# A change to a kernel

A Trainium2 kernel in Tile. Each change is traced through the code before it is run; then its result is given, and at the end why.

## The inputs

From the reference program:

~~~python
D_MODEL = 1024
BATCH = 1
SEQ = 256
DEPTH = 1
N_META = 16
DN_HEADS = 4
DN_HEAD_DIM = 128
DN_WIDTH = DN_HEADS * DN_HEAD_DIM
DN_CONV = 4
DN_CHUNK = 64
SB_HEADS = 8
SB_HEAD_DIM = 64
SB_WIDTH = SB_HEADS * SB_HEAD_DIM
SB_BLOCK = 128
N_BRANCH = 2
IN_COLS = 4 * DN_WIDTH + 2 * DN_HEADS + 3 * SB_WIDTH + N_BRANCH * D_MODEL
SPLIT_POINTS = [3 * DN_WIDTH, 4 * DN_WIDTH, 4 * DN_WIDTH + DN_HEADS, 4 * DN_WIDTH + 2 * DN_HEADS,
                4 * DN_WIDTH + 2 * DN_HEADS + 3 * SB_WIDTH]
COL_DN_V0 = 2 * DN_WIDTH
COL_SB_V0 = 4 * DN_WIDTH + 2 * DN_HEADS + 2 * SB_WIDTH
N_GROUPS = 4
EXPERTS_PER_GROUP = 8
TOP_K_IN_GROUP = 2
EXPERT_FF = 256
DEEPNORM_ALPHA = (2.0 * DEPTH) ** 0.25
DEEPNORM_BETA = (8.0 * DEPTH) ** -0.25
LN_EPS = 1e-5
RMS_EPS = 1e-6
kernel_name = "hybrid_gdn_stickbreak_hiermoe_block"
~~~

The reference program's inputs, by name, type and shape:

~~~text
x: float32 [1, 256, 1024]
meta_tokens: float32 [16, 1024]
ln_emb_g: float32 [1024]
ln_emb_b: float32 [1024]
w_in: float32 [1, 1024, 5640]
b_gate: float32 [1, 2, 1024]
dn_conv_w: float32 [1, 4, 1536]
dn_a_log: float32 [1, 4]
dn_dt_bias: float32 [1, 4]
dn_norm_g: float32 [1, 128]
w_branch_dn: float32 [1, 512, 1024]
w_branch_sb: float32 [1, 512, 1024]
w_out: float32 [1, 1024, 1024]
ln1_g: float32 [1, 1024]
ln1_b: float32 [1, 1024]
router_group_w: float32 [1, 1024, 4]
router_group_b: float32 [1, 4]
router_expert_w: float32 [1, 4, 1024, 8]
router_expert_b: float32 [1, 4, 8]
expert_w_gate: float32 [1, 4, 8, 1024, 256]
expert_w_up: float32 [1, 4, 8, 1024, 256]
expert_w_down: float32 [1, 4, 8, 256, 1024]
ln2_g: float32 [1, 1024]
ln2_b: float32 [1, 1024]
~~~

## The kernel

This version passes the check below. Parts that the changes do not touch are left out, as marked.

~~~python
from contextlib import ExitStack
import concourse.bass as bass
import concourse.tile as tile
from concourse import mybir
from concourse._compat import with_exitstack
F32 = mybir.dt.float32
F32R = mybir.dt.float32r
BF16 = mybir.dt.bfloat16
I32 = mybir.dt.int32
U32 = mybir.dt.uint32
AF = mybir.ActivationFunctionType
ALU = mybir.AluOpType
AX = mybir.AxisListType
PSUM = bass.MemoryType.PSUM
P = 128
D = 1024
KT = 8
NM = 16
NT = 256
L = NM + NT
HD = 4
HS = 8
NG = 4
EG = 8
NE = NG * EG
FF = 256
CAP = 64
QC = 32
NSLOT = 2 * NT
GU_EX, DN_EX = 4, 3
# ... lines 31 to 37 stand in the diff
POOL_ADD = ()
RT_AT = 2
XR_AT = (0, 6)
NW2 = 13
LN_EPS = 1e-5
RMS_EPS = 1e-6
ALPHA = 2.0 ** 0.25
NEG = -1.0e30
def f32(ap):
    return ap.bitcast(F32)
def bc(ap, shape):
    return ap.broadcast_to(shape)
def weave(fill, *chains):
    done = [0.0] * len(chains)
    live = [True] * len(chains)
    for _ in fill:
        for i, (g, n) in enumerate(chains):
            done[i] += n
            while live[i] and done[i] >= 1.0:
                done[i] -= 1.0
                live[i] = next(g, "end") != "end"
def drain(g):
    for _ in g:
        pass
@with_exitstack
def block_kernel(ctx: ExitStack, tc: tile.TileContext, io, out, dbg=None):
    nc = tc.nc
    V, A, G, T, S = nc.vector, nc.scalar, nc.gpsimd, nc.tensor, nc.sync
    ctx.enter_context(tc.manual_schedule(engines={mybir.EngineType.Pool}))
    A.preload_act_table_set("silu_and_others")
    const = ctx.enter_context(tc.tile_pool(name="const", bufs=1))
    psp_cm = tc.tile_pool(name="psp", bufs=1, space=PSUM)
    psp = psp_cm.__enter__()
    PB = {"acc": 2, "gd": 3, "sb": 3}
    def ps(tag, name):
        return psp.tile([P, 512], F32, tag=tag, bufs=PB[tag], name=name)
    def v4(t):
        return t.rearrange("p (h t) -> p h t", h=HD)
    late_cm = tc.tile_pool(name="late", bufs=1)
    lt = ctx.enter_context(late_cm)
    rg = ctx.enter_context(tc.tile_pool(name="rg", bufs=1, reuse_waits="tile"))
    br_cm = tc.tile_pool(name="br", bufs=1)
    br = br_cm.__enter__()
    ht_cm = tc.tile_pool(name="ht", bufs=1)
    ht = ht_cm.__enter__()
    pools = {"hx": ctx.enter_context(tc.tile_pool(name="hx", bufs=1, side="right", reuse_waits="tile"))}
    glp = ctx.enter_context(tc.tile_pool(name="glp", bufs=1, side="right", reuse_waits="tile"))
    x0_cm = tc.tile_pool(name="x0", bufs=1)
    x0 = x0_cm.__enter__()
    hx = pools["hx"].tile([P, 2048], F32, name="h1", tag="rd", bufs=1).rearrange("p (t d) -> p t d", t=2)
    xt = [hx[:, t, :] for t in range(2)]
    xm = x0.tile([NM, D], F32, name="xm")
    rows = x0.tile([P, P], F32, name="rows")
    S.dma_start(xm, io["meta_tokens"])
    S.dma_start(xt[0], io["x"][:P, :])
    A.dma_start(rows[0:8, :], io["ln_emb_g"].rearrange("(r p) -> r p", p=P))
    S.dma_start(xt[1], io["x"][P:, :])
    A.dma_start(rows[8:16, :], io["ln_emb_b"].rearrange("(r p) -> r p", p=P))
    A.dma_start(rows[16:64, :], io["dn_conv_w"].rearrange("j (r p) -> (j r) p", p=P))
    A.dma_start(rows[64:80, :], io["b_gate"].rearrange("j (r p) -> (j r) p", p=P))
    A.dma_start(rows[80:81, :], io["dn_norm_g"].rearrange("(r p) -> r p", p=P))
# ... lines 99 to 105 left out
    wba = ht.tile([P, KT, 8], F32, name="wba")
    alog = ht.tile([P, HD], F32, name="alog")
    dtb = ht.tile([P, HD], F32, name="dtb")
# ... lines 109 to 149 left out
    for i in range(5):
        T.matmul(ps("acc", f"warm{i}"), warm[:, :P], warm, start=True, stop=True)
    xstat = {}
    for i, xa, n in ((2, xm, NM), (0, xt[0], P), (1, xt[1], P)):
        xstat[i] = norm_stats(xa, n, f"e{i}")
    for i, xa, n in ((2, xm, NM), (0, xt[0], P), (1, xt[1], P)):
        mv, r = xstat[i]
        V.tensor_scalar(xa[:n], xa[:n], mv[:n, 0:1], r[:n], op0=ALU.subtract, op1=ALU.mult)
    ptr = ps("gd", "ptr")
    T.transpose(ptr[:, :NROW], rows[:NROW, :], ident[:NROW, :NROW])
    cols = ht.tile([P, NROW], F32, name="cols")
    A.copy(cols, ptr[:, :NROW])
    gcol = lambda k: cols[:, k:k + 1]
    bcol = lambda k: cols[:, 8 + k:9 + k]
    ccol = lambda j, r: cols[:, 16 + 12 * j + r:17 + 12 * j + r]
    bgcol = lambda r: cols[:, 64 + r:65 + r]
    ngcol = cols[:, 80:81]
    hTh = ht.tile([P, KT, L], F32R, name="hTh")
    hTl = ht.tile([P, KT, L], F32R, name="hTl")
    for k in range(KT):
        pt = ps("gd" if k % 2 else "sb", f"pt{k}")
        for xa, n, c0 in ((xt[0], P, NM), (xm, NM, 0), (xt[1], P, NM + P)):
            T.transpose(pt[:, c0:c0 + n], xa[:n, k * P:(k + 1) * P], ident[:n, :n])
        hf = x0.tile([P, L], F32, name=f"hf{k}", tag="hf", bufs=3)
        if k % 4:
            A.activation(hf, pt[:, :L], AF.Identity, bias=bcol(k), scale=gcol(k))
            V.tensor_copy(hTh[:, k, :], hf)
        else:
            V.tensor_scalar(hf, pt[:, :L], gcol(k), bcol(k), op0=ALU.mult, op1=ALU.add)
            A.copy(hTh[:, k, :], hf)
        V.tensor_sub(hTl[:, k, :], hf, f32(hTh[:, k, :]))
    x0_cm.__exit__(None, None, None)
    gs_cm = tc.tile_pool(name="gs", bufs=1, reuse_waits="tile")
    mx = gs_cm.__enter__()
    wring = []
    def load_split(src, name, pool=None, bufs=WB, sub=None):
        a, b = src.shape[1:]
        wring.append(name)
        raw = lt.tile([P, 1024], F32, name=f"wr_{name}", tag=f"wr{len(wring) % WR}").rearrange("p (a b) -> p a b", a=a)
        both = (pool or rg).tile([P, 2048], F32R, name=f"ws_{name}", tag="rd", bufs=bufs)
        wh, wl = (both[:, i * 1024:(i + 1) * 1024].rearrange("p (a b) -> p a b", a=a) for i in range(2))
        S.dma_start(raw, src)
        A.copy(wh, raw)
        (sub or V).tensor_sub(wl, raw, f32(wh))
        return wh, wl
    def mm3(pt, lh, ll, rh, rl, first, last):
        T.matmul(pt, lh, rh, start=first, stop=False)
        T.matmul(pt, lh, rl, start=False, stop=False)
        T.matmul(pt, ll, rh, start=False, stop=last)
    w_in = io["w_in"].rearrange("(k p) c -> p k c", p=P)
    todo, split = [], []
    def columns(c0, n, n0, use):
        todo.extend((c0 + j * P, n0, use, j) for j in range(n // P))
    def project(n):
        for _ in range(n):
            i = project.i
            while len(split) < min(i + WB, len(todo)):
                c = todo[len(split)][0]
                split.append(load_split(w_in[:, :, c:c + P], f"in{c}", sub=V if len(split) in DVE_SUB else G))
            c, n0, use, j = todo[i]
            wh, wl = split[i]
# ... lines 211 to 222 stand in the diff
    idb = const.tile([P, P], BF16, name="idb")
    ltb = const.tile([P, P], BF16, name="ltb")
    negu = ht.tile([P, P], BF16, name="negu")
    negm = ht.tile([P, P], BF16, name="negm")
    off = {b: ht.tile([P, P], F32, name=f"off{b}") for b in (4, 8, 16, 32, 64, 128)}
    n2 = ht.tile([P, P], F32, name="n2")
    def masks():
        G.memset(hsel, 1.0)
        G.affine_select(hsel, hsel, pattern=[[-16, HD]], compare_op=ALU.is_ge, fill=0.0, base=0, channel_multiplier=1)
        G.affine_select(hsel, hsel, pattern=[[16, HD]], compare_op=ALU.is_ge, fill=0.0, base=15, channel_multiplier=-1)
        yield
        G.tensor_sub(lt_, le, ident)
        G.tensor_copy(ltb, lt_)
        G.tensor_sub(ltm, lem, ident[:64, :64])
        yield
        G.tensor_copy(idb, ident)
        G.tensor_scalar(negu, gt, NEG, None, op0=ALU.mult)
        yield
        G.tensor_scalar(negm, gt, 1.0, -NEG, op0=ALU.subtract, op1=ALU.mult)
        yield
        for b, m in off.items():
            v, o = (t.rearrange("p (r c j) -> p r c j", c=2, j=b // 2) for t in (m, ones))
            G.affine_select(v, o, pattern=[[b, P // b], [256, 2], [0, b // 2]], compare_op=ALU.is_ge, fill=0.0, base=b // 2 - 1 - 256, channel_multiplier=-1)
            if b < P:
                G.affine_select(v, v, pattern=[[-b, P // b], [0, 2], [0, b // 2]], compare_op=ALU.is_ge, fill=0.0, base=0, channel_multiplier=1)
            yield
        G.memset(n2, -1.0)
        same(n2, 2, P)
        G.affine_select(n2, n2, pattern=[[-1, P]], compare_op=ALU.not_equal, fill=1.0, base=0, channel_multiplier=1)
        yield
    qkv = mx.tile([P, 12, L], F32, name="qkv")
    qT = lambda h: qkv[:, h, :]
    kT = lambda h: qkv[:, 4 + h, :]
    vT = lambda h: qkv[:, 8 + h, :]
    def conv_use(r):
        def use(pt, j):
            y = qkv[:, r + j, :]
            A.activation(y, pt[:, :L], AF.Identity, scale=ccol(3, r + j))
            for s in (1, 2, 3):
                V.scalar_tensor_tensor(y[:, s:], pt[:, :L - s], ccol(3 - s, r + j), y[:, s:], op0=ALU.mult, op1=ALU.add)
            A.activation(y, y, AF.Silu)
        return use
    zT = mx.tile([P, 4, NT], F32, name="zT")
    def z_use(pt, j):
        A.activation(zT[:, j, :], pt[:, NM:L], AF.Sigmoid)
        V.scalar_tensor_tensor(zT[:, j, :], pt[:, NM:L], ngcol, zT[:, j, :], op0=ALU.mult, op1=ALU.mult)
    odT = [br.tile([P, HD, NT], F32R, name=f"od{n}") for n in "hl"]
    sqT = mx.tile([P, 4, NT], F32, name="sqT")
    skT = mx.tile([P, 4, L], F32, name="skT")
    sv = [mx.tile([P, 512], F32, name=f"sv{i}") for i in range(2)]
    svm = [mx.tile([64, 512], F32, name=f"svm{i}") for i in range(2)]
    for t in svm:
        V.memset(t, 0.0)
    osT = [br.tile([P, 4, NT], F32R, name=f"os{n}") for n in "hl"]
    N0, N1 = NM + P, NM + 2 * P
    wms = [mx.tile([P, 64], F32, name=f"wm{i}") for i in range(4)]
    for w in wms:
        V.memset(w, 0.0)
    def sq_use(pt, j):
        A.copy(sqT[:, j, :], pt[:, NM:L])
    def sk_use(pt, j):
        A.copy(skT[:, j, :], pt[:, :L])
    def sv_use(pt, j):
        t = mx.tile([P, L], F32, name=f"svT{j}", tag="svT", bufs=2)
        A.copy(t, pt[:, :L])
        svt.append(t)
    svt = []
    def sv_turn():
        for j in range(4):
            while len(svt) <= j:
                yield
            yield
            t, pt2 = svt[j], ps("sb", f"psv{j}")
            for i, (n, c0) in enumerate(((P, NM), (P, NM + P), (NM, 0))):
                T.transpose(pt2[:n, i * P:(i + 1) * P], t[:, c0:c0 + n], ident)
            cs = slice(j * P, (j + 1) * P)
            for i in range(2):
                A.copy(sv[i][:, cs], pt2[:, i * P:(i + 1) * P])
                A.copy(svm[i][32 * i:32 * i + NM, cs], pt2[:NM, 2 * P:3 * P])
            yield
    gate = br.tile([P, 16, NT], F32, name="gate")
    def gate_use(pt, j):
        A.activation(gate[:, j, :], pt[:, NM:L], AF.Sigmoid, bias=bgcol(j))
    columns(512, 512, 0, conv_use(4))
    columns(2056, 512, NM, sq_use)
    columns(2568, 512, 0, sk_use)
    columns(0, 512, 0, conv_use(0))
    columns(1024, 512, 0, conv_use(8))
    columns(3080, 512, 0, sv_use)
# ... lines 312 to 339 stand in the diff
        T.transpose(pbt[:64, 16:24], baT[:, :64], ident[:8, :8])
        pb2 = pbt[:, :16].rearrange("p (c e) -> p c e", c=2)
        V.tensor_copy(bb[:, :8].rearrange("p (c h) -> p c h", c=2), pb2[:, :, :4])
        V.tensor_add(aa[:, :8].rearrange("p (c h) -> p c h", c=2), pb2[:, :, 4:], bc(dtb[:, None, :], [P, 2, HD]))
        V.tensor_copy(jm[:, 0, :], pbt[:64, 16:20])
        V.tensor_add(jm[:, 1, :], pbt[:64, 20:24], dtb[:64])
        V.tensor_mul(jm, jm, bc(hsel[:, None, :], [64, 2, HD]))
        V.tensor_reduce(bb[:64, 8:9], jm[:, 0, :], axis=AX.X, op=ALU.add)
        V.tensor_reduce(aa[:64, 8:9], jm[:, 1, :], axis=AX.X, op=ALU.add)
    gg = mx.tile([P, 9], F32, name="gg")
    beta = mx.tile([P, 9], F32, name="beta")
    dec = mx.tile([P, 3, 8], F32, name="dec")
    decm = mx.tile([64, 1], F32, name="decm")
    nedec = mx.tile([P, 8], F32, name="nedec")
    edec = lambda c: dec[:, 0, 4 * c:4 * c + 4]
# ... lines 355 to 363 stand in the diff
        V.tensor_copy(xin[:, 2, :8].rearrange("p (c h) -> p c h", c=2), bc(alog[:, None, :], [P, 2, HD]))
        V.memset(xin[64:, 2, 8:9], 0.0)
        je = mx.tile([64, HD], F32, name="je")
        V.tensor_mul(je, alog[:64], hsel)
        V.tensor_reduce(xin[:64, 2, 8:9], je, axis=AX.X, op=ALU.add)
        A.activation(xin, xin, AF.Exp)
        u, eal = xin[:, 1, :], xin[:, 2, :]
        V.tensor_scalar_add(beta, xin[:, 0, :], 1.0)
        V.reciprocal(beta, beta)
        zz = mx.tile([P, 9], F32, name="zz")
        V.tensor_scalar_add(zz, u, 2.0)
        V.reciprocal(zz, zz)
        V.tensor_mul(zz, zz, u)
        z2 = mx.tile([P, 9], F32, name="z2")
        V.tensor_mul(z2, zz, zz)
        poly = mx.tile([P, 9], F32, name="poly")
        V.tensor_scalar_mul(poly, z2, 1.0 / 17.0)
        for d in (15, 13, 11, 9, 7, 5, 3):
            V.scalar_tensor_tensor(poly, poly, 1.0 / d, z2, op0=ALU.add, op1=ALU.mult)
        V.scalar_tensor_tensor(poly, poly, 1.0, zz, op0=ALU.add, op1=ALU.mult)
        V.tensor_scalar_mul(poly, poly, 2.0)
        V.scalar_tensor_tensor(poly, aa, 0.0, poly, op0=ALU.max, op1=ALU.add)
        V.scalar_tensor_tensor(gg, poly, -1.0, eal, op0=ALU.mult, op1=ALU.mult)
        for _ in range(9):
            yield
        pdc = ps("gd", "pdc")
        T.matmul(pdc[:, 0:8], le, gg[:, :8], start=True, stop=True)
        T.matmul(pdc[:, 8:16], gt, gg[:, :8], start=True, stop=True)
        T.matmul(pdc[:, 16:24], ones, gg[:, :8], start=True, stop=True)
        T.matmul(pdc[:64, 24:25], gtm, gg[:64, 8:9], start=True, stop=True)
        A.activation(dec.rearrange("p a b -> p (a b)"), pdc[:, :24], AF.Exp)
        A.activation(decm, pdc[:64, 24:25], AF.Exp)
        V.tensor_scalar_mul(nedec, dec[:, 0, :], -1.0)
        yield
    def invert(n, nh, mtf, name, box, tag):
        bufs = 1 if n == 64 else 2
        def pst(nm):
            return ps(tag, f"{nm}{name}")[:n, :nh * n].rearrange("p (h t) -> p h t", h=nh)
        def level(b):
            mb = mx.tile([n, nh, n], F32R, name=f"mb{b}{name}", tag=f"mb{n}", bufs=2 * bufs)
            G.tensor_tensor(mb, mtf, bc(off[b][:n, None, :n], [n, nh, n]), op=ALU.mult)
            return mb
        pT = mx.tile([n, nh, n], F32R, name=f"pT{name}", tag=f"pT{n}", bufs=bufs)
        pN = mx.tile([n, nh, n], F32R, name=f"pN{name}", tag=f"pN{n}", bufs=bufs)
        V.tensor_mul(pT, mtf, bc(n2[:n, None, :n], [n, nh, n]))
        mb = level(4)
        yield
# ... lines 411 to 414 left out
        A.copy(pN, p0)
        yield
        b, top = 4, 16 if n == 64 else P
        while b <= top:
# ... lines 419 to 423 left out
            A.copy(xo, px)
# ... lines 425 to 440 left out
        V.tensor_sub(xo, bc(ident[:n, None, :n], [n, nh, n]), pe_)
# ... lines 442 to 447 left out
        box.append(tT)
# ... lines 449 to 451 left out
        return mx.tile([P, P], F32, name="junk", tag="junk", bufs=2)
    def meta(box):
        kTm = mx.tile([P, 64], F32, name="kTm")
        vTm = mx.tile([P, 64], F32, name="vTm")
        V.tensor_copy(kTm.rearrange("p (h t) -> p h t", h=HD), qkv[:, 4:8, :NM])
        yield
        pk = ps("sb", "pkm")
# ... lines 459 to 464 left out
        sm = mx.tile([64, 1], F32, name="sm")
        V.reciprocal(sm, ssm)
        V.tensor_mul(sm, sm, beta[:64, 8:9])
        vscm = mx.tile([64, P], F32, name="vscm")
        coefm = mx.tile([64, 1], F32, name="coefm")
        V.tensor_mul(coefm, sm, decm)
        coef4 = mx.tile([64, HD], F32, name="coef4")
        V.tensor_scalar(coef4, hsel, coefm, None, op0=ALU.mult)
        kdm = mx.tile([64, HD, P], F32, name="kdm")
        for h in range(HD):
            A.activation(kdm[:, h, :], pk[:64, :P], AF.Copy, scale=coef4[:, h:h + 1])
        yield
        am = mx.tile([64, 64], F32, name="am")
        V.tensor_scalar(am, gtm, gg[:64, 8:9], None, op0=ALU.mult)
        yield
        pd = ps("sb", "pdm")
        T.matmul(pd[:64, :64], am, lem, start=True, stop=True)
        T.matmul(pd[:64, 64:128], kTm, kTm, start=True, stop=True)
        em = mx.tile([64, 64], F32, name="em")
        A.activation(em, pd[:64, :64], AF.Exp)
        V.tensor_mul(em, em, ltm)
        mtfm = mx.tile([64, 1, 64], F32, name="mtfm")
        V.scalar_tensor_tensor(mtfm[:, 0, :], pd[:64, 64:128], sm, em, op0=ALU.mult, op1=ALU.mult)
        V.tensor_add(mtfm[:, 0, :], mtfm[:, 0, :], ident[:64, :64])
        yield
        inv = []
        yield from invert(64, 1, mtfm, "m", inv, "sb")
        while not v_there:
            yield "idle"
        V.tensor_copy(vTm.rearrange("p (h t) -> p h t", h=HD), qkv[:, 8:12, :NM])
        yield
        pv = ps("sb", "pvm")
        T.transpose(pv[:64, P:2 * P], vTm, ident)
        A.activation(vscm, pv[:64, P:2 * P], AF.Copy, scale=vsm)
        yield
        T.matmul(pv[:64, :P], inv[0][:, 0, :], vscm, start=True, stop=True)
        vpm = mx.tile([64, P], F32, name="vpm")
        A.copy(vpm, pv[:64, :P])
        yield
        pS = ps("sb", "pSm")
        for h in range(HD):
            T.matmul(pS[:, h * P:(h + 1) * P], kdm[:, h, :], vpm, start=True, stop=True)
        St = mx.tile([P, HD, P], F32, name="St0", tag="St", bufs=2)
        A.copy(St.rearrange("p h t -> p (h t)"), pS)
        box.append(St)
        yield
# ... lines 511 to 517 stand in the diff
        pD = v4(ps(tag, f"pD{c}"))
        for h in range(HD):
            T.matmul(pD[:, h, :], Aall[:, h, :], le, start=True, stop=False)
# ... lines 521 to 527 stand in the diff
        for h in range(HD):
            T.transpose(pk[:, h, :], kT(h)[:, tok], ident)
        ssk = mx.tile([P, HD], F32, name=f"ssk{c}")
        for h in range(HD):
            A.activation(junk(), pk[:, h, :], AF.Square, accum_out=ssk[:, h:h + 1])
        kd = None
        if c == 0:
            kd = mx.tile([P, HD, P], F32, name=f"kd{c}")
            V.tensor_mul(kd, pk, bc(esuf(c)[:, :, None], [P, HD, P]))
        V.tensor_scalar_add(ssk, ssk, RMS_EPS)
        s = mx.tile([P, HD], F32, name=f"s{c}")
        V.reciprocal(s, ssk[:, :HD])
        V.tensor_mul(s, s, beta[:, 4 * c:4 * c + 4])
        vs = mx.tile([P, HD], F32, name=f"vs{c}")
        G.tensor_tensor(vs, ssk[:, :HD], half[:, :HD], op=ALU.pow)
        yield
        pG = v4(ps(tag, f"pG{c}"))
        for h in range(HD):
            T.matmul(pG[:, h, :], kT(h)[:, tok], kT(h)[:, tok], start=True, stop=True)
        mtf = mx.tile([P, HD, P], F32, name=f"mtf{c}", tag="mtf", bufs=2)
        for h in range(HD):
            V.scalar_tensor_tensor(mtf[:, h, :], pG[:, h, :], s[:, h:h + 1], Es[:, h, :], op0=ALU.mult, op1=ALU.mult)
        V.tensor_add(mtf, mtf, bc(ident[:, None, :], [P, HD, P]))
        yield
        inv = []
        yield from invert(P, HD, mtf, f"c{c}", inv, tag)
        while not v_there:
            yield "idle"
        pq = v4(ps(tag, f"pq{c}"))
        for h in range(HD):
            T.transpose(pq[:, h, :], qT(h)[:, tok], ident)
        rq = mx.tile([P, HD], F32, name=f"rq{c}")
        for h in range(HD):
            A.activation(junk(), pq[:, h, :], AF.Square, accum_out=rq[:, h:h + 1])
        V.tensor_scalar(rq, rq, RMS_EPS, float(P), op0=ALU.add, op1=ALU.mult)
        G.tensor_tensor(rq, rq, mhalf, op=ALU.pow)
        yield
        pv = v4(ps(tag, f"pv{c}"))
        for h in range(HD):
            T.transpose(pv[:, h, :], vT(h)[:, tok], ident)
        vsc = mx.tile([P, HD, P], F32, name=f"vsc{c}", tag="vsc", bufs=2)
        V.tensor_mul(vsc, pv, bc(vs[:, :, None], [P, HD, P]))
        yield
        pQ = v4(ps(tag, f"pQ{c}"))
        for h in range(HD):
            T.matmul(pQ[:, h, :], kT(h)[:, tok], qT(h)[:, tok], start=True, stop=True)
        V.tensor_mul(E, pQ, E)
        box.append((kd, rq, s, inv[0], vsc, E))
        yield
    def scan_state(c, st, box):
        kd, rq, s, tT, vsc, QL = box[0]
        St = st[-1]
        tok = slice(NM + c * P, NM + (c + 1) * P)
        pkS = v4(ps("gd", f"pkS{c}"))
        for h in range(HD):
            T.matmul(pkS[:, h, :], kT(h)[:, tok], St[:, h, :], start=True, stop=True)
        for h in range(HD):
            V.scalar_tensor_tensor(vsc[:, h, :], pkS[:, h, :], nedec[:, 4 * c + h:4 * c + h + 1], vsc[:, h, :], op0=ALU.mult, op1=ALU.add)
        yield
        yield
        pvp = v4(ps("gd", f"pvp{c}"))
        for h in range(HD):
            T.matmul(pvp[:, h, :], tT[:, h, :], vsc[:, h, :], start=True, stop=True)
        vt = mx.tile([P, HD, P], F32, name=f"vt{c}", tag="vt", bufs=1)
        V.tensor_mul(vt, pvp, bc(s[:, :, None], [P, HD, P]))
        yield
# ... lines 594 to 600 stand in the diff
            pS = v4(ps("gd", f"pS{c}"))
            for h in range(HD):
                T.matmul(pS[:, h, :], kd[:, h, :], vt[:, h, :], start=True, stop=True)
            Sn = mx.tile([P, HD, P], F32, name=f"St{c + 1}", tag="St", bufs=2)
            for h in range(HD):
                V.scalar_tensor_tensor(Sn[:, h, :], St[:, h, :], etot(c)[:, h:h + 1], pS[:, h, :], op0=ALU.mult, op1=ALU.add)
            st.append(Sn)
        yield
        pqv = v4(ps("gd", f"pqv{c}"))
        for h in range(HD):
            T.matmul(pqv[:, h, :], QL[:, h, :], vt[:, h, :], start=True, stop=True)
        V.tensor_add(o, o, pqv)
        sso = mx.tile([P, HD], F32, name=f"sso{c}")
        for h in range(HD):
            A.activation(junk(), o[:, h, :], AF.Square, accum_out=sso[:, h:h + 1])
        V.tensor_mul(sso, sso, rq)
        V.tensor_mul(sso, sso, rq)
        V.tensor_scalar(sso, sso, 1.0 / P, RMS_EPS, op0=ALU.mult, op1=ALU.add)
        G.tensor_tensor(sso, sso, mhalf, op=ALU.pow)
# ... lines 620 to 632 stand in the diff
        if dbg and "odT" in dbg:
            S.dma_start(dbg["odT"][:, :, c * P:(c + 1) * P], of)
        yield
    def turns(*chains):
        live = list(chains)
        while live:
            for g in list(live):
                if next(g, "end") == "end":
                    live.remove(g)
                else:
                    yield
    def delta_net():
        st, boxes = [], ([], [])
        yield from gating()
# ... lines 647 to 652 stand in the diff
            pz = [ps("sb", f"pz{2 * j + e}") for e in range(2)]
            for c, (c0, n) in enumerate(((0, N0), (N0, N1))):
                for e, r in enumerate(half_):
                    T.matmul(pz[e][:, c0:c0 + n], sqT[r, j, c * P:(c + 1) * P], skT[r, j, :n], start=True, stop=False)
                for e in range(2):
                    T.matmul(pz[e][:, c0 + n - P:c0 + n], idb, negm, start=False, stop=True)
            for e in range(2):
                h = 2 * j + e
                sg = mx.tile([P, N0 + N1], F32, name=f"sg{h}", tag="sg", bufs=4)
                kp = mx.tile([P, N0 + N1], F32, name=f"kp{h}", tag="kp", bufs=2)
                A.activation(kp, pz[e][:, :N0 + N1], AF.Sigmoid, scale=-0.125)
                A.activation(sg, pz[e][:, :N0 + N1], AF.Sigmoid, scale=0.125)
                for c0, n in ((0, N0), (N0, N1)):
                    k_ = kp[:, c0:c0 + n][:, ::-1]
                    V.tensor_tensor_scan(k_, k_, bc(one1, [P, n]), 1.0, op0=ALU.mult, op1=ALU.mult)
                    V.tensor_mul(sg[:, c0 + NM:c0 + n - 1], sg[:, c0 + NM:c0 + n - 1], kp[:, c0 + NM + 1:c0 + n])
                wm = wms[h % 4]
                two = lambda t, o: t[:, o:o + 2 * N0].rearrange("p (c n) -> p c n", c=2)[:, :, :NM]
                V.tensor_mul(wm.rearrange("p (c n) -> p c n", c=2)[:, :, :NM], two(sg, 0), two(kp, 1))
                sgs[h] = sg, wm
        def turned(j):
            out = []
            for h in (2 * j, 2 * j + 1):
                sg, wm = sgs.pop(h)
                pw = ps("sb", f"pw{h}")
                for i, c0 in enumerate((NM, N0 + NM, N0 + NM + P)):
                    T.transpose(pw[:, i * P:(i + 1) * P], sg[:, c0:c0 + P], ident)
                T.transpose(pw[:64, 3 * P:4 * P], wm, ident)
                wT = mx.tile([P, 3, P], F32, name=f"wT{h}", tag="wT", bufs=2)
                A.copy(wT.rearrange("p a b -> p (a b)"), pw[:, :3 * P])
                wTm = mx.tile([64, P], F32, name=f"wTm{h}", tag="wTm", bufs=2)
                V.tensor_copy(wTm, pw[:64, 3 * P:4 * P])
                out.append((wT, wTm))
            return out
        def values(j, ws_):
            po = ps("sb", f"po{j}")
            for i in range(4):
                for e, (wT, wTm) in enumerate(ws_):
                    o, hc = po[half_[e]], slice(64 * (2 * j + e), 64 * (2 * j + e) + 64)
                    if i == 0:
                        T.matmul(o[:, :NT], sv[0][:, hc], wT[:, :2, :].rearrange("p a b -> p (a b)"), start=True, stop=False)
                    elif i == 1:
                        T.matmul(o[:, P:NT], sv[1][:, hc], wT[:, 2, :], start=False, stop=False)
                    else:
                        c = i - 2
                        T.matmul(o[:, c * P:(c + 1) * P], svm[c][:, hc], wTm, start=False, stop=c == 1)
            osf = mx.tile([P, NT], F32, name=f"osf{j}", tag="osf", bufs=2)
            A.copy(osf, po[:, :NT])
            A.copy(osT[0][:, j, :], osf)
            V.tensor_sub(osT[1][:, j, :], osf, f32(osT[0][:, j, :]))
            if dbg and "osT" in dbg:
                S.dma_start(dbg["osT"][:, j, :], osf)
        scores(0)
        yield
        for j in range(4):
            if j + 1 < 4:
                scores(j + 1)
                yield
            ws_ = turned(j)
            yield
            values(j, ws_)
            yield
    def parameter_rows():
        for _ in range(32):
            yield
        G.memset(f32(RB), 0.0)
        G.memset(self_, 0.0)
        G.memset(lnr, 0.0)
        G.memset(asc, 1.0)
        for i in (0, 32):
            G.affine_select(self_, self_, pattern=[[-1, 24]], compare_op=ALU.not_equal, fill=1.0, base=-i, channel_multiplier=1)
        for i, v in ((40, ALPHA), (32, 1.0), (8, ALPHA)):
            G.affine_select(asc, asc, pattern=[[0, 1]], compare_op=ALU.is_ge, fill=v, base=-i, channel_multiplier=1)
        for i, nm in enumerate(("ln1_g", "ln1_b", "ln2_g", "ln2_b", "ln_emb_g", "ln_emb_b")):
            for r in (0, 32):
                S.dma_start(lnr[r + 4 * i:r + 4 * i + 4, :], io[nm].rearrange("(n c) -> n c", n=4))
        V.tensor_scalar(lnr, lnr, asc, None, op0=ALU.mult)
        A.copy(sel, self_)
        A.copy(RB[:24], lnr[:24])
        A.copy(lnh[32:], lnr[32:])
        V.tensor_sub(RB[32:], lnr[32:], f32(lnh[32:]))
    def row(pt, i, n, start, stop):
        for q in range(2):
            c = 4 * i + 2 * n + q
# ... lines 737 to 742 stand in the diff
    v_there.append(True)
    weave(project(4), (dn, R2), (svc, 1.0))
    wr = glp.tile([P, 512], F32, name="wr", tag="gl", bufs=1)[:, :KT * (NG + NE)].rearrange("p (k c) -> p k c", k=KT)
    S.dma_start(wr[:, :, :NG], io["router_group_w"].rearrange("(k p) c -> p k c", p=P))
    for g in range(NG):
        S.dma_start(wr[:, :, NG + g * EG:NG + (g + 1) * EG], io["router_expert_w"][g].rearrange("(k p) e -> p k e", p=P))
    weave(project(20), (svc, 1.0), (dn, R3), (sbr, R4), (parameter_rows(), 1.0))
    drain(dn)
    drain(sbr)
    pe_cm.__exit__(None, None, None)
    gs_cm.__exit__(None, None, None)
    ht_cm.__exit__(None, None, None)
    ex_cm = tc.tile_pool(name="ex", bufs=1, side="right", reuse_waits="tile")
    ex = ctx.enter_context(ex_cm)
    raw = {}
    pools["ex"], pools["rg"] = ex, rg
    gu_order = ["ex"] * GU_EX + ["ee"] * GU_EE + ["mp"] * GU_MP
    dn_order = ["ex"] * DN_EX + ["rg"] * WB + ["hx"]
    taken = {"gu": 0, "rd": 0}
    def unit(tag, name):
        order = gu_order if tag == "gu" else dn_order
        k = order[taken[tag] % len(order)]
        taken[tag] += 1
        return pools[k].tile([P, 4096 if tag == "gu" else 2048], F32, name=name, tag=tag, bufs=order.count(k))
    def load_gu(*es):
        for e in es:
            if e < NE:
                raw[e] = [unit("gu", f"gu{e}").rearrange("p (a k f) -> p a k f", a=2, k=KT), None]
                for a_, nm in enumerate(("expert_w_gate", "expert_w_up")):
                    S.dma_start(raw[e][0][:, a_], io[nm][e].rearrange("(p k) f -> p k f", k=KT))
    def load_dn(*es):
        for e in es:
            if e < NE:
                raw[e][1] = unit("rd", f"dn{e}").rearrange("p (r d) -> p r d", r=2)
                S.dma_start(raw[e][1], io["expert_w_down"][e].rearrange("(p r) d -> p r d", r=2))
    keep = ctx.enter_context(tc.tile_pool(name="keep", bufs=1, side="right"))
    tl_cm = tc.tile_pool(name="tl", bufs=1, side="right", reuse_waits="tile")
    tl = tl_cm.__enter__()
    mgT = [tl.tile([P, KT, NT], F32R, name=f"mg{n}") for n in "hl"]
    stream, ahead = [], []
    for f in range(0, KT, 2):
        for nm in ("w_branch_dn", "w_branch_sb"):
            stream.append((io[nm][:, f * P:(f + 2) * P].rearrange("(k p) c -> p k c", p=P), f"{nm}{f}"))
    for n in range(2):
        for k in range(0, KT, 2):
            stream.append((io["w_out"][k * P:(k + 2) * P, n * 512:(n + 1) * 512].rearrange("(k p) c -> p k c", p=P), f"o{n}{k}"))
    def weights(i):
        while len(ahead) < min(i + WB, 13):
            src, name = stream[len(ahead)]
            ahead.append(load_split(src, name, sub=G if len(ahead) in POOL_SUB else V))
        return ahead[i]
    ln1r = tl.tile([2 * KT, P], F32, name="ln1r")
    S.dma_start(ln1r[:KT, :], io["ln1_g"].rearrange("(r p) -> r p", p=P))
    S.dma_start(ln1r[KT:, :], io["ln1_b"].rearrange("(r p) -> r p", p=P))
# ... lines 797 to 801 left out
    def router():
        S.dma_start(bias[:, :NG], io["router_group_b"].partition_broadcast(P))
        S.dma_start(bias[:, NG:], io["router_expert_b"].partition_broadcast(P))
        S.dma_start(g1, io["ln1_g"].rearrange("(p k) -> p k", k=KT))
        S.dma_start(b1, io["ln1_b"].rearrange("(p k) -> p k", k=KT))
        plc = ps("gd", "plc")
        T.transpose(plc[:, :2 * KT], ln1r, ident[:2 * KT, :2 * KT])
        ln1c = tl.tile([P, 2 * KT], F32, name="ln1c")
        A.copy(ln1c, plc[:, :2 * KT])
        for i, (o, c) in enumerate(((wrb, KT), (wr, 0))):
            G.tensor_tensor(o, wr, bc(ln1c[:, c:c + KT][:, :, None], [P, KT, NG + NE]), op=ALU.mult)
            V.tensor_reduce(wrk[:, i, :], o.rearrange("p k c -> p c k"), axis=AX.X, op=ALU.add)
        pws = ps("gd", "pws")[:, :2 * (NG + NE)].rearrange("p (i c) -> p i c", i=2)
        T.matmul(pws, bc(one1, [P, P]), wrk, start=True, stop=True)
        V.tensor_add(bias, bias, pws[:, 0, :])
        V.tensor_copy(wsum, pws[:, 1, :])
    def residual(n):
        for i, op in ((4, ALU.mult), (5, ALU.add)):
            pt = ps("gd", f"pem{i}{n}")
            row(pt, i, n, True, True)
            gb = tl.tile([P, 512], F32, name=f"gb{i}{n}", tag="gbr", bufs=2)
            A.copy(gb, pt)
# ... lines 824 to 826 left out
    for f in range(0, KT, 2):
        ws = [(weights(f), odT), (weights(f + 1), osT)]
        for j in range(2):
            cs = slice(j * P, (j + 1) * P)
            pts = []
            for b, ((wh, wl), o_) in enumerate(ws):
                pt = ps("acc" if b else "sb", f"pbr{f + j}_{b}")
                for k in range(4):
                    mm3(pt[:, :NT], wh[:, k, cs], wl[:, k, cs], o_[0][:, k, :], o_[1][:, k, :], k == 0, k == 3)
                pts.append(pt)
# ... lines 837 to 841 left out
            A.copy(mgT[0][:, f + j, :], t0)
# ... lines 843 to 851 left out
    wo = wo_cm.__enter__()
# ... lines 853 to 858 left out
    def logits_half(t, n):
        pt = ps("sb", f"h1T{t}{n}")
# ... lines 861 to 863 left out
        A.copy(h1T, pt.rearrange("p (k t) -> p k t", k=4))
# ... lines 865 to 867 left out
    def logits(t, pool):
# ... lines 869 to 872 left out
        V.tensor_scalar(nmr, nmu, r, None, op0=ALU.mult)
# ... lines 874 to 876 left out
        A.activation(h1[t], h1[t], AF.Identity, bias=nmr, scale=r)
        for l_, n in ((xnh, "h"), (xnl, "l")):
            l_.append(pool.tile([P, 1024], F32R, name=f"xn{n}{t}", tag=f"xn{t}{n}").rearrange("p (k q) -> p k q", k=KT))
        A.dma_start(spill[t * P:(t + 1) * P, :], h1[t])
        A.copy(xnh[t], hv[t])
# ... lines 882 to 896 left out
    def route(t):
# ... lines 898 to 901 left out
        d3 = bc(desc[:, None, :], [P, NG, EG])
        x3 = lambda m: bc(m[:, :, None], [P, NG, EG])
# ... lines 904 to 906 left out
        V.tensor_reduce(b, a, axis=AX.X, op=ALU.max)
        V.tensor_scalar(og, a, b, None, op0=ALU.is_equal)
        x, ms = el, []
        for i in range(2):
# ... lines 911 to 917 left out
            ms.append(m)
# ... lines 919 to 922 left out
        gaps.append((ms, og))
        if t == 0:
            gap(0)
    plgs = [ps("gd", f"plg{t}")[:, :NG + NE] for t in range(2)]
    for n in range(2):
        pts = [ps("acc", f"pw{n}_{t}") for t in range(2)]
# ... lines 929 to 934 left out
        for t, i in steps:
            wh, wl = ws[i] if n else weights(8 + i)
            ts_ = slice(t * P, (t + 1) * P)
            for k in range(2):
                kk = 2 * i + k
                mm3(pts[t], mgT[0][:, kk, ts_], mgT[1][:, kk, ts_], wh[:, k, :], wl[:, k, :], kk == 0, kk == KT - 1)
# ... lines 941 to 967 left out
    ms = tc.manual_schedule(engines={mybir.EngineType.PE, mybir.EngineType.Activation, mybir.EngineType.DVE})
    ms.__enter__()
# ... lines 970 to 988 left out
    def warm_up(src, n, name):
        pwm = pm("g", name)
        for _ in range(n):
# ... lines 992 to 1004 left out
    V.tensor_tensor_scan(offs[:, 1:], bc(one1, [P, NE]), rkc[:, 2, :], 1.0, op0=ALU.mult, op1=ALU.add)
# ... lines 1006 to 1008 left out
    A.copy(cnt, pr[:1, 2 * NE:3 * NE])
    at_pos = rtn[0]
    pos = rt("pos", 2, NE)
    V.tensor_add(pos, rk, bc(offs[:, None, :NE], [P, 2, NE]))
    V.scalar_tensor_tensor(pos, rk, float(CAP), pos, op0=ALU.is_lt, op1=ALU.mult)
    at_q2 = rtn[0]
    q2, psel = rt("q2", 2, 2, NE), rt("psel", 2, 2)
    V.tensor_mul(q2, AA, bc(pos[:, None, :, :], [P, 2, 2, NE]))
    V.tensor_reduce(psel, q2, axis=AX.X, op=ALU.add)
# ... lines 1018 to 1049 left out
    def slot_at(e, eng):
        if e in early:
            return early.pop(e)
        et = mybir.EngineType.Activation if eng is A else mybir.EngineType.DVE
        return nc.values_load(offi[0:1, e:e + 1], engines=(et,), min_val=0, max_val=min(NSLOT, e * CAP))
    def slots(u, i, eng, part=0):
# ... lines 1056 to 1060 left out
        (A.copy if eng is A else V.tensor_copy)(xsd[u, part][:, :, w * i:w * i + w], win)
# ... lines 1062 to 1093 left out
    def rest():
# ... lines 1095 to 1102 left out
        V.scalar_tensor_tensor(t0, rk, 1.0, asb, op0=ALU.add, op1=ALU.mult)
        V.tensor_scalar_add(mrk, t0, -1.0)
        ge, gp = r2("ge", NG), r2("gp")
        V.tensor_sub(ge, gl, bc(gm, [P, 2, NG]))
        A.activation(ge, ge, AF.Sigmoid, scale=-1.0)
        ws_ = []
        for i in range(2):
            w_ = r2(f"w{i}")
            A.activation(w_, dm, AF.Sigmoid, scale=(1.0, -1.0)[i])
            ws_.append(w_)
# ... lines 1113 to 1121 left out
        V.tensor_reduce(gp, ge, axis=AX.X, op=ALU.add)
        V.reciprocal(gp, gp)
        for i, w_ in enumerate(ws_):
            V.tensor_mul(w_, w_, gp)
            V.tensor_mul(CW[i], AA[:, i], bc(w_, [P, 2, NE]))
        V.tensor_add(cov, CW[0], CW[1])
        V.scalar_tensor_tensor(cov, rk, float(CAP), cov, op0=ALU.is_ge, op1=ALU.mult)
# ... lines 1129 to 1157 left out
    def ranks():
# ... lines 1159 to 1161 left out
        A.copy(rkT, prk[:NE, :NT])
    def scatter_map(u, part=0):
        pt = ptd[u, part] = pm("t", f"pt{u}{part}")
        for e, c in cols_of(u):
            T.matmul(pt[c, NT:], bc(idb[:NE, e:e + 1], [NE, QC]), rkT, start=True, stop=True)
# ... lines 1167 to 1172 left out
    def turn(u, part=0):
# ... lines 1174 to 1177 left out
        A.copy(hd[(u + part) % 2], pt[:, :NT].rearrange("p (r s) -> p r s", r=2))
    yyn = [0]
    def down(u, n, tag, part=0, at=None):
        py = pm(tag, f"py{u}{n}{part}")
# ... lines 1182 to 1186 left out
        A.copy(yy[:, 0, :], py)
# ... lines 1188 to 1197 left out
    def overflow(t, hT, ow):
# ... lines 1199 to 1205 left out
        with tc.For_i(0, NE, 1) as e:
# ... lines 1207 to 1209 left out
            for k2 in range(0, KT, 2):
                ogu = ow[:, :1024].rearrange("p (i k f) -> p i k f", k=2, i=2)
                for i, nm in enumerate(("expert_w_gate", "expert_w_up")):
                    S.dma_start(ogu[:, i], io[nm][one].rearrange("o (p k) f -> p (o k) f", k=KT)[:, k2:k2 + 2, :])
# ... lines 1214 to 1223 left out
            A.copy(oT.rearrange("p a b -> p (a b)"), pt[:, :NT])
            for n in range(2):
                cs_ = slice(n * 512, (n + 1) * 512)
                odn = ow[:, 1024:].rearrange("p (r d) -> p r d", r=2)
                S.dma_start(odn, io["expert_w_down"][one].rearrange("o (p r) d -> p (o r) d", r=2)[:, :, cs_])
# ... lines 1229 to 1231 left out
    three = (mybir.EngineType.PE, mybir.EngineType.Activation, mybir.EngineType.DVE)
# ... lines 1233 to 1235 left out
    def four(u):
# ... lines 1237 to 1243 left out
        most = nc.values_load(cmi[0:1, u:u + 1], engines=three, min_val=0, max_val=NT)
# ... lines 1245 to 1308 left out
    def second_rows():
        both = unit("rd", "gb").rearrange("p (t d) -> p t d", t=2)
        g2b2.extend(both[:, i, :] for i in range(2))
        for i, n, tag in ((2, 0, "g"), (3, 0, "y"), (2, 1, "g"), (3, 1, "t")):
            pt = pm(tag, f"ln2{i}{n}")
            row(pt, i, n, True, True)
            A.copy(g2b2[i - 2][:, n * 512:(n + 1) * 512], pt)
# ... lines 1316 to 1342 left out
    A.activation(o, y[1][1], AF.Identity, bias=nr2[:, 1, :], scale=rs2[:, 1, :])
# ... lines 1344 to 1351 left out
_SHAPES = {
    "x": (NT, D), "meta_tokens": (NM, D), "ln_emb_g": (D,), "ln_emb_b": (D,), "w_in": (D, 5640), "b_gate": (2, D),
    "dn_conv_w": (4, 1536), "dn_a_log": (HD,), "dn_dt_bias": (HD,), "dn_norm_g": (P,), "w_branch_dn": (512, D),
# ... lines 1355 to 1358 left out
def kernel(**inputs):
    import numpy as np
    import concourse.bacc as bacc
    from concourse.bass_utils import run_bass_kernel_spmd
    nc = bacc.Bacc("TRN2", target_bir_lowering=False, num_devices=1, dynamic_dma_scratch_size=1024)
    arrays, io = {}, {}
    for name, shape in _SHAPES.items():
        a = np.ascontiguousarray(np.asarray(inputs[name]).reshape(shape))
        arrays[name] = a
        io[name] = nc.dram_tensor(name, shape, mybir.dt.from_np(a.dtype), kind="ExternalInput").ap()
    out = nc.dram_tensor("out", (NT, D), F32, kind="ExternalOutput").ap()
    with tile.TileContext(nc) as tc:
        block_kernel(tc, io, out)
    r = run_bass_kernel_spmd(nc, [arrays], core_ids=[0])
    return r.results[0]["out"].reshape(1, NT, D)
~~~

## The check

Each version is built for the chip and then run in the instruction-level simulator with its race detector on. The run must end, and the outputs must be finite and agree with the reference within bounds. A version can fail by a data race, a semaphore race, a deadlock, NaN or inf, wrong values, a read of memory that it has not written, or a refusal by the build. The simulator fills memory that was never written with NaN and refuses most reads of bytes that still belong to an earlier tile. Tile gives a tile its slot at its first write; tiles of one tag take their slots in the order in which the code first writes them, while other ready work may be reordered; a deadlock over slots is found when the kernel is built.

## Change 1, to the kernel above

~~~diff
--- before.py
+++ after.py
@@ -31,7 +31,7 @@
 GU_EE, GU_MP = 2, 1
 WB = 3
 WR = 3
-R1, R2, R3, R4 = 1.15, 0.8, 0.35, 0.22
+R1, R2, R3, R4 = 1.0, 0.8, 0.35, 0.22
 DVE_SUB = (6, 8, 10)
 NW1 = 9
 POOL_SUB = (1, 3)
@@ -211,12 +211,22 @@
             pt = ps("sb" if i % 2 and i < 4 else "acc", f"pj{c}")
             for k in range(KT):
                 mm3(pt[:, n0:L], wh[:, k, :], wl[:, k, :], hTh[:, k, n0:], hTl[:, k, n0:], k == 0, k == KT - 1)
+                if i == 0:
+                    mm3(pba[:8, :L], wbh[:, k, :], wbl[:, k, :], hTh[:, k, :], hTl[:, k, :], k == 0, k == KT - 1)
                 if k == KT - 1:
                     use(pt, j)
                     project.i += 1
                 if k % 2:
                     yield
     project.i = 0
+    A.dma_start(wba, io["w_in"][:, 2048:2056].rearrange("(k p) c -> p k c", p=P))
+    A.dma_start(alog, io["dn_a_log"].partition_broadcast(P))
+    A.dma_start(dtb, io["dn_dt_bias"].partition_broadcast(P))
+    wbh = mx.tile([P, KT, 8], F32R, name="wbh")
+    wbl = mx.tile([P, KT, 8], F32R, name="wbl")
+    V.tensor_copy(wbh, wba)
+    V.tensor_sub(wbl, wba, f32(wbh))
+    pba = ps("acc", "pba")
     hsel = ht.tile([64, HD], F32, name="hsel")
     lt_ = ht.tile([P, P], F32, name="lt_")
     ltm = ht.tile([64, 64], F32, name="ltm")
@@ -312,28 +322,17 @@
     columns(1536, 512, NM, z_use)
     columns(3592, 2 * D, NM, gate_use)
     mk = masks()
-    pe_cm = tc.manual_schedule(engines={mybir.EngineType.PE})
-    pe_cm.__enter__()
-    weave(project(4), (mk, 0.375))
-    A.dma_start(wba, io["w_in"][:, 2048:2056].rearrange("(k p) c -> p k c", p=P))
-    A.dma_start(alog, io["dn_a_log"].partition_broadcast(P))
-    A.dma_start(dtb, io["dn_dt_bias"].partition_broadcast(P))
-    wbh = mx.tile([P, KT, 8], F32R, name="wbh")
-    wbl = mx.tile([P, KT, 8], F32R, name="wbl")
-    V.tensor_copy(wbh, wba)
-    V.tensor_sub(wbl, wba, f32(wbh))
-    pba = ps("acc", "pba")
-    for k in range(KT):
-        mm3(pba[:8, :L], wbh[:, k, :], wbl[:, k, :], hTh[:, k, :], hTl[:, k, :], k == 0, k == KT - 1)
     baT = mx.tile([8, 64 + NT], F32, name="baT")
     bb = mx.tile([P, 9], F32, name="bb")
     aa = mx.tile([P, 9], F32, name="aa")
     jm = mx.tile([64, 2, HD], F32, name="jm")
     V.memset(bb, 0.0)
     V.memset(aa, 0.0)
-    A.copy(baT[:, 64:], pba[:8, NM:L])
-    A.copy(baT[:, :64].rearrange("p (h t) -> p h t", h=HD), bc(pba[:8, None, :NM], [8, HD, NM]))
     def gate_columns():
+        A.copy(baT[:, 64:], pba[:8, NM:L])
+        A.copy(baT[:, :64].rearrange("p (h t) -> p h t", h=HD), bc(pba[:8, None, :NM], [8, HD, NM]))
+        for _ in range(2):
+            yield
         pbt = ps("gd", "pbt")
         for c in range(2):
             T.transpose(pbt[:, c * 8:c * 8 + 8], baT[:, 64 + c * P:64 + (c + 1) * P], ident[:8, :8])
@@ -355,9 +354,7 @@
     esuf = lambda c: dec[:, 1, 4 * c:4 * c + 4]
     etot = lambda c: dec[:, 2, 4 * c:4 * c + 4]
     def gating():
-        for _ in range(2):
-            yield
-        gate_columns()
+        yield from gate_columns()
         xin = mx.tile([P, 3, 9], F32, name="xin")
         V.tensor_scalar_mul(xin[:, 0, :], bb, -1.0)
         V.scalar_tensor_tensor(xin[:, 1, :], aa, -1.0, aa, op0=ALU.mult, op1=ALU.min)
@@ -511,7 +508,7 @@
     def local(c, box):
         tok = slice(NM + c * P, NM + (c + 1) * P)
         tag = ("gd", "sb")[c]
-        Aall = mx.tile([P, HD, P], F32, name=f"Aall{c}", tag="gtmp", bufs=2)
+        Aall = mx.tile([P, HD, P], F32, name=f"Aall{c}", tag="gtmp", bufs=3)
         gc = gg[:, 4 * c:4 * c + 4]
         V.tensor_mul(Aall, bc(gt[:, None, :], [P, HD, P]), bc(gc[:, :, None], [P, HD, P]))
         yield
@@ -521,7 +518,7 @@
             T.matmul(pD[:, h, :], idb, negu, start=False, stop=True)
         E = mx.tile([P, HD, P], F32, name=f"E{c}", tag="E", bufs=2)
         A.activation(E, pD, AF.Exp)
-        Es = mx.tile([P, HD, P], F32, name=f"Es{c}", tag="gtmp", bufs=2)
+        Es = mx.tile([P, HD, P], F32, name=f"Es{c}", tag="gtmp", bufs=3)
         V.tensor_mul(Es, E, bc(lt_[:, None, :], [P, HD, P]))
         yield
         pk = v4(ps(tag, f"pk{c}"))
@@ -594,7 +591,7 @@
         pqS = v4(ps("gd", f"pqS{c}"))
         for h in range(HD):
             T.matmul(pqS[:, h, :], qT(h)[:, tok], St[:, h, :], start=True, stop=True)
-        o = mx.tile([P, HD, P], F32, name=f"o{c}", tag="gtmp", bufs=2)
+        o = mx.tile([P, HD, P], F32, name=f"o{c}", tag="gtmp", bufs=3)
         for h in range(HD):
             A.activation(o[:, h, :], pqS[:, h, :], AF.Copy, scale=edec(c)[:, h:h + 1])
         if c == 0:
@@ -620,13 +617,15 @@
         V.tensor_mul(sso, sso, rq)
         for h in range(HD):
             A.activation(o[:, h, :], o[:, h, :], AF.Copy, scale=sso[:, h:h + 1])
-        yield
-        yield
-        yield
+        os_.append(o)
+        yield
+    os_ = []
+    def out_turned(c):
+        o = os_[c]
         poT = v4(ps("gd", f"poT{c}"))
         for h in range(HD):
             T.transpose(poT[:, h, :], o[:, h, :], ident)
-        of = mx.tile([P, HD, P], F32, name=f"of{c}", tag="gtmp", bufs=2)
+        of = mx.tile([P, HD, P], F32, name=f"of{c}", tag="gtmp", bufs=3)
         V.tensor_mul(of, poT, zT[:, :, c * P:(c + 1) * P])
         A.copy(odT[0][:, :, c * P:(c + 1) * P], of)
         V.tensor_sub(odT[1][:, :, c * P:(c + 1) * P], of, f32(odT[0][:, :, c * P:(c + 1) * P]))
@@ -647,6 +646,11 @@
         yield from turns(local(0, boxes[0]), local(1, boxes[1]), meta(st))
         for c in range(2):
             yield from scan_state(c, st, boxes[c])
+            yield
+        for c in range(2):
+            for _ in range(2):
+                yield
+            yield from out_turned(c)
     def stick_breaking():
         sgs, half_ = {}, [slice(64 * e, 64 * e + 64) for e in range(2)]
         def scores(j):
@@ -737,6 +741,10 @@
             T.matmul(pt[:, q * NT:(q + 1) * NT], bc(sel[:, c:c + 1], [56, P]), RB, start=start, stop=stop)
     dn = delta_net()
     sbr = stick_breaking()
+    pe_cm = tc.manual_schedule(engines={mybir.EngineType.PE})
+    pe_cm.__enter__()
+    weave(project(1), (mk, 0.375))
+    weave(project(3), (mk, 0.375), (dn, 1.0))
     svc = sv_turn()
     weave(project(8), (mk, 0.375), (dn, R1))
     weave(project(8), (dn, R1))
~~~

### Trace

1. Hunks in order.
 - R1 drops from 1.15 to 1.0; this is the weave rate of `dn`.
 - `project` issues the pba matmuls during trip i == 0. The wba/alog/dtb loads, wbh/wbl and `pba` ("acc" tag, 2 banks) move up before the masks.
 - The old block, with `pe_cm` and `weave(project(4), (mk, 0.375))`, goes. The baT copies move into `gate_columns`, now a generator with two yields.
 - `gating` takes `yield from gate_columns()`.
 - Tag "gtmp" goes from 2 to 3 slots (Aall, Es, o, of): 2 KiB more per partition.
 - The tail of `scan_state` becomes `out_turned(c)`, fed by the list `os_`.
 - `delta_net` adds yields and calls `out_turned` for both chunks after both scans.
 - `pe_cm` is entered late, then `project(1)` with mk, then `project(3)` with mk and dn at 1.0.

2. Is pba legal beside pj512? On trip 0, `pt` is "acc" and `pba` is "acc": two tiles in two banks. Each runs its own group, start at k == 0 and stop at k == 7. The Trainium skill's PSUM page says a first matmul clears the bits of its own 2 KiB bank only, so the interleaving k by k harms neither sum. The operands wbh/wbl are written by V before, with hTh/hTl written earlier. Closed by `pba = ps("acc", "pba")`, a tile of its own.

3. Can the "acc" slots lock up? The first writes run warm0..4, pj512, pba; i = 1 is "sb", i = 2 "acc", i = 3 "sb", i = 4 "acc". The i = 2 tile takes pj512's bank after `use(pt, j)`, or pba's after its readers, whichever is free. The i = 4 tile needs pba's bank or the other. The pba readers are the two `A.copy(baT...)`, run at the first `next(dn)`, which falls at the first yield of project(3), trip i = 1. PE has no need of a later instruction to free it. No lock here.

4. Does `dn` now outrun the values it reads? `project` yields at k = 1, 3, 5, 7: four yields a trip. So project(1) gives 4 fills, project(3) 12, project(8) 32. `weave` restarts `done` at 0 on each call, and within one fill mk goes before dn.

5. mk's steps, from `masks`:
 - 1: hsel
 - 2: lt_, ltb, ltm
 - 3: idb, negu
 - 4: negm
 - 5 to 10: off[4], off[8], off[16], off[32], off[64], off[128]
 - 11: n2

 At 0.375 a step falls on fills 3, 6, 8, 11, 14, 16, 19 of a call. project(1), 4 fills: step 1 at fill 3. project(3), 12 fills: steps 2, 3, 4, 5 at fills 3, 6, 8, 11. project(8): step 6 at 3, step 7 at 6, step 8 at 8, step 9 at 11, step 10 at 14, step 11 at 16. So `G.memset(n2, -1.0)` is issued in fill 16 of project(8).

6. dn's steps, one per fill from project(3) on. Next 1: the baT copies, first yield of `for _ in range(2)`. Next 2: second yield. Next 3: pbt, bb, aa, jm, xin, the poly, gg, then the first of `for _ in range(9)`. hsel (mk step 1, in project(1)) and alog/dtb are there by then. Next 11 is the ninth yield; next 12 is pdc and the exps. So project(3) uses exactly 12 nexts, and project(8) fill m is next 12 + m.

7. From there `turns(local(0..), local(1..), meta(st))` yields after each chain's step, so fills 1, 4, 7, 10, 13 are local(0) steps 1 to 5. Left-out lines inside meta cannot shift this, since each round gives every chain one step. The bodies of local up to its invert call are all printed.
 - Step 1 (fill 1): Aall from gt and gg.
 - Step 2 (fill 4): pD with `T.matmul(pD[:, h, :], idb, negu, start=False, stop=True)`, E, Es with lt_. idb, negu, lt_ were written in mk steps 2 and 3. Sound.
 - Step 3 (fill 7): pk transposes of kT. The k heads come from trips 0 to 3, all used by the end of project(3). Sound.
 - Step 4 (fill 10): pG, mtf.
 - Step 5 (fill 13): `yield from invert(P, HD, mtf, ...)`.

8. What does invert read first? `V.tensor_mul(pT, mtf, bc(n2[:n, None, :n], [n, nh, n]))`, then `level(4)` with off[4]. off[4] is mk step 5, present. n2 is mk step 11, issued in fill 16. The read is issued in fill 13, three fills earlier. No other printed line writes n2: `n2 = ht.tile([P, P], F32, name="n2")` only makes the tile, and memset, `same` and affine_select all stand in mk step 11.

9. Did the old order hold? Before: project(4) gave mk 6 steps (fills 3, 6, 8, 11, 14, 16), and n2 came at fill 14 of project(8). dn started at that project(8), with invert at next 25, at rate 1.15 fill 22. So 14 came before 22. The change starts dn 12 nexts earlier and loses one mk step to the split weave, giving 16 after 13. The lower R1 slows dn too little. The miscount is real, not a misreading of the rate.

10. Can the dependency tracker mend it? Tile derives its order from the traced order of accesses. A read traced before the write becomes a write-after-read edge: the Pool memset waits for the VectorE read. So no schedule puts the write first; the read meets memory without n2's data. local(1) reads the same tile at fill 14, also early.

11. Remaining places. off[8] is step 6, fill 3, before any invert level above 4; off[16] and later masks are needed several rounds on. "gtmp" order is Aall0, Aall1, Es0, Es1, o0, o1, of0, of1. With 3 slots, Es1 takes Aall0's after pD0. o0 and o1 stay live together while of0 takes the third, and of1 takes o0's or another freed slot. This closes. `os_` is filled by both scans before `o = os_[c]` runs. `pe_cm` is entered before the first project, and no printed PE work stands between the old place and the new.

12. Weighing. The n2 read before its only write is certain on every schedule and the earliest met; every other suspicion closed. The forecast is a refusal over never-written memory at local(0)'s `V.tensor_mul(pT, ...)`; NaN spreading from it is the lesser alternative.

Verdict before the run: it reads memory that it has not written, or goes out of bounds (chance of passing: 4 in 100).

### Result

The version read memory that it had not written, or went out of bounds.

~~~text
RuntimeError: Attempt to read data for sbuf tensor n2_266 (id: 63) accessed memory that's uninitialized
~~~

## Trying a fix

Steps 8 to 10 found this fault: the uninitialized n2_266 is the tile `n2`, read in fill 13 and written in fill 16. A repair must issue its write before fill 13; moving that block ahead of the `off` loop keeps the change's early start and both rates.

~~~diff
--- before.py
+++ after.py
@@ -251,4 +251,8 @@
         G.tensor_scalar(negm, gt, 1.0, -NEG, op0=ALU.subtract, op1=ALU.mult)
         yield
+        G.memset(n2, -1.0)
+        same(n2, 2, P)
+        G.affine_select(n2, n2, pattern=[[-1, P]], compare_op=ALU.not_equal, fill=1.0, base=0, channel_multiplier=1)
+        yield
         for b, m in off.items():
             v, o = (t.rearrange("p (r c j) -> p r c j", c=2, j=b // 2) for t in (m, ones))
@@ -257,8 +261,4 @@
                 G.affine_select(v, v, pattern=[[-b, P // b], [0, 2], [0, b // 2]], compare_op=ALU.is_ge, fill=0.0, base=0, channel_multiplier=1)
             yield
-        G.memset(n2, -1.0)
-        same(n2, 2, P)
-        G.affine_select(n2, n2, pattern=[[-1, P]], compare_op=ALU.not_equal, fill=1.0, base=0, channel_multiplier=1)
-        yield
     qkv = mx.tile([P, 12, L], F32, name="qkv")
     qT = lambda h: qkv[:, h, :]
~~~

`n2` becomes mask step 5, fill 11 of project(3). The six `off` masks become steps 6 to 11, at fills 3, 6, 8, 11, 14 and 16 of project(8). `level(4)` reads off[4] in fill 13, and the next step of local(0) comes in fill 16, after that fill's mask step. No tile is added. The remaining risk is a later fault that the stop at `n2` hid, in the left-out lines or the reordered tail. Chance of passing: 86 in 100.

The patched version passed the check.

The run confirms that writing `n2` as mask step 5 is enough for the check; the patched version was not run on a chip. It cures the fault, since the write now precedes the read in code order. It keeps both rates and the early start of `dn`. It gives up slack: each `off` mask comes one step later, `off[128]` in fill 16. The demand above for a write before fill 13 was too strict: `mk` goes before `dn` within a fill, so a write in fill 13 itself would also precede the read, and a later start of `dn` would be another repair.

## Why change 1 failed

The rule comes from the message and the generator order: a tile must be written, in code order, before a read like this `V.tensor_mul`, and Tile keeps an overlapping write and read of the same tile in the order in which the code puts them. Before the change, `dn` started in `project(8)` itself, which left `n2` eight fills of slack. On a chip (not run) the failing order would feed stale SBUF bytes into the inverse.

The trace in hindsight. The forecast was right. Step 8 decided it, on the counts in steps 5 to 7, which the recount bears out; step 9's 14 before 22 for the passing kernel also holds. The result settles that an early read of `n2` is met, as step 12 ranked it; the message does not name the reader. Step 11's claim that later masks are "needed several rounds on" rests on left-out lines of `invert`. In the failing version off[16], off[32] and off[64] are in any case written by fill 11, and off[128] in fill 14, before `local(0)` takes its next step in fill 16. The trace named no second fault, and the patched version met none.

To carry over. When a change starts one woven generator earlier or splits its weave, recount on which fill the other generator writes each shared tile, with the fractions reset at every `weave` call, and compare it with the first read.
